# A change to a kernel

A Trainium2 kernel in Tile for eight cores. Each change is traced through the code before it is run; then its result is given, and at the end why.

## The inputs

From the reference program:

~~~python
D_MODEL = 4096
BATCH = 1
SEQ = 256
DEPTH = 1
MIX_WIDTH = 2 * D_MODEL
D_SSM = MIX_WIDTH // 2
SSM_HEADDIM = 64
SSM_HEADS = D_SSM // SSM_HEADDIM
SSM_GROUPS = 8
SSM_HEADS_PER_GROUP = SSM_HEADS // SSM_GROUPS
SSM_STATE = 128
SSM_CHUNK = 128
D_XBC = D_SSM + 2 * SSM_GROUPS * SSM_STATE
D_LRU = MIX_WIDTH - D_SSM
LRU_BLOCK = 256
LRU_HEADS = D_LRU // LRU_BLOCK
LRU_C = 8.0
CONV_WIDTH = 4
NORM_EPS = 1e-5
DEEPNORM_ALPHA = (2.0 * DEPTH) ** 0.25
DEEPNORM_BETA = (8.0 * DEPTH) ** -0.25
SPLIT_SIZES = (D_SSM, D_XBC, SSM_HEADS, D_LRU, D_LRU)
SPLIT_POINTS = tuple(int(v) for v in np.cumsum(SPLIT_SIZES)[:-1])
D_IN_PROJ = sum(SPLIT_SIZES)
kernel_name = "hymba_style_ssd_rglru_deepnorm"
_first_inputs = setup_float32
_narrow_inputs = setup_float32
~~~

The reference program's inputs, by name, type and shape, before any split over the cores:

~~~text
x: bfloat16 [1, 256, 4096]
w_in: bfloat16 [1, 4096, 18496]
ssd_conv_w: bfloat16 [1, 4, 6144]
ssd_conv_b: bfloat16 [1, 6144]
ssd_dt_bias: bfloat16 [1, 64]
ssd_a_log: bfloat16 [1, 64]
ssd_d: bfloat16 [1, 64]
ssd_norm_w: bfloat16 [1, 4096]
lru_conv_w: bfloat16 [1, 4, 4096]
lru_conv_b: bfloat16 [1, 4096]
lru_wa: bfloat16 [1, 16, 256, 256]
lru_ba: bfloat16 [1, 16, 256]
lru_wx: bfloat16 [1, 16, 256, 256]
lru_bx: bfloat16 [1, 16, 256]
lru_lambda: bfloat16 [1, 4096]
w_out: bfloat16 [1, 8192, 4096]
ln_g: bfloat16 [1, 4096]
ln_b: bfloat16 [1, 4096]
~~~

## The kernel

This version passes the check below. Parts that the changes do not touch are left out, as marked.

~~~python
import ml_dtypes
import numpy as np
import concourse.bass as bass
import concourse.tile as tile
from concourse import mybir
from concourse.libnrt import PhysicalAddress, get_dma_mask_from_physical, logical_to_physical_core_id
A = mybir.ActivationFunctionType
OP = mybir.AluOpType
BF = mybir.dt.bfloat16
F32 = mybir.dt.float32
ALL = ("core_a", "core_b", "hbm")
ALPHA = 2.0 ** 0.25
EPS = 1e-5
S = 256
KT = 32
GROUPS = [list(range(8))]
def input_shard_spec():
    return {
        "w_out": (None, None, ALL),
        "ssd_dt_bias": (None, ALL),
        "ssd_a_log": (None, ALL),
        "ssd_d": (None, ALL),
# ... lines 23 to 32 left out
    }
def _consts(nc):
    bf = ml_dtypes.bfloat16
    s = np.arange(128)[:, None]
# ... lines 37 to 53 left out
def kernel(tc: tile.TileContext, ins: dict, outs: list) -> None:
# ... lines 55 to 67 left out
    ):
        ident = cp.tile([128, 128], BF, name="ident")
        pid = nc.sync.partition_id()
        bc_off = pid * 128 + (pid % 2) * 896 + 4096
        def bank(name, tag, shape=(128, 512), dt_=F32):
            return po.tile(list(shape), dt_, name=name, tag=tag)
        xT = cp.tile([128, 16, S], BF, name="xT")
        xG = cp.tile([128, 16, S], BF, name="xG")
        ev_s = cp.tile([128, 8, 1024], BF, name="evs")
        ev_l = cp.tile([128, 8, 1024], BF, name="evl")
        stg = [cp.tile([128, 8, 2], F32, name=f"stg{h}") for h in range(2)]
        og = [cp.tile([128, 8, wd], BF, name=f"og{h}") for h, wd in enumerate((512, 256, 256))]
        bcx = cp.tile([128, 2, 256], BF, name="bcx")
        def xk(kt):
            return xT[:, kt, :] if kt < 16 else xG[:, kt - 16, :]
        xcs = [None] * 4
        def x_chunk(c, eng, split=1):
            t = rp.tile([128, 2, 512], BF, name="xc", tag="xc", bufs=2)
            w_ = 512 // split
            for i in range(split):
                eng.dma_start(out=t[:, :, i * w_:(i + 1) * w_],
                              in_=x[0, :, c * 512 + i * w_:c * 512 + (i + 1) * w_].rearrange("(h p) c -> p h c", p=128))
            xcs[c] = t
        with tc.collective(replica_groups=GROUPS, sems=9,
                           shared_outs=[ev_s[:], ev_l[:], stg[0][:], stg[1][:], og[0][:], og[1][:], og[2][:], bcx[:],
                                        xG[:]]) as cc, \
                tc.manual_schedule(engines={mybir.EngineType.Pool}):
            def gather(i, dst, src, pattern):
                inc = cc.remote_dma_broadcast_einops(dst, src, remote_sem=cc.sems[i], repeat=pattern)
                cc.wait_inc(cc.sems[i], inc, acquire=[dst])
            def place(arm):
                r = arm.logical % 8
                return r, [logical_to_physical_core_id(arm.logical - r + i, arm.node_id_4) for i in range(8)]
            def put(arm, phys, r, to, dst, src, sem):
                pa_ = PhysicalAddress.from_phys(phys[to], arm.node_id_4)
                cc.remote_dma(dst, src, remote_sem=cc.sems[sem], pid=pa_.pnc, routing_id=pa_.rid,
                              dma_engine_mask=get_dma_mask_from_physical(phys[r], phys[to]))
            def engines(phys, r, to):
                return bin(get_dma_mask_from_physical(phys[r], phys[to])).count("1")
            nc.scalar.dma_start(out=ident[:], in_=c_id[:, :])
            x_chunk(0, nc.scalar, 2)
            x_chunk(1, nc.scalar)
            depth = 4
            stream = []
            def load(dst, src):
                d = nc.sync.dma_start(out=dst, in_=src)
                stream.append(d.ins)
                if len(stream) > 16:
                    tc.add_manual_dep(d.ins, stream[-1 - depth].name,
                                      mybir.DependencyInfo(mybir.DependencyClass.Sync, mybir.DependencyReason.DATA),
                                      reason="bounded load queue")
            def w_block(c, off, split=1):
                t = wp.tile([128, 4, 512], BF, name="w", tag="w")
                n = 4 // split
                for i in range(split):
                    r0 = c * 512 + i * n * 128
                    load(
                        t[:, i * n:(i + 1) * n, :],
                        w_in[0, r0:r0 + n * 128, bass.ds(pid * 512 + off, 512)].rearrange("(k p) c -> p k c", p=128))
                return t
            def wo_block(b):
                t = wp.tile([128, 4, 512], BF, name="wo", tag="w")
                load(
                    t[:], w_out[0, b * 512:(b + 1) * 512, :].rearrange("(k p) c -> p k c", p=128))
                return t
            def bc_block(c, k0=0, k1=4, t=None):
                if t is None:
                    t = wp.tile([128, 4, 256], BF, name="wbc", tag="wbc", bufs=4)
                load(
                    t[:, k0:k1, :],
                    w_in[0, c * 512 + k0 * 128:c * 512 + k1 * 128, bass.ds(bc_off + 4096, 256)].rearrange(
                        "(k p) c -> p k c", p=128))
                return t
            prow = cp.tile([66, 128], BF, name="prow")
            dcol8 = cp.tile([8, 1], BF, name="dcol8")
            hb = cp.tile([128, 2, 8], BF, name="hb")
            cw, cb_ = ins["ssd_conv_w"], ins["ssd_conv_b"]
            def params_a(pid):
                dma = nc.gpsimd.dma_start
                for k in range(4):
                    dma(out=prow[k * 4:(k + 1) * 4, :],
                        in_=cw[0, k, bass.ds(pid * 512, 512)].rearrange("(j c) -> j c", c=128))
                off = pid * 128 + (pid % 2) * 896 + 4096
                for k in range(4):
                    dma(out=prow[16 + 2 * k:18 + 2 * k, :],
                        in_=cw[0, k, bass.ds(off, 256)].rearrange("(t c) -> t c", c=128))
                dma(out=prow[24:28, :], in_=cb_[0, bass.ds(pid * 512, 512)].rearrange("(j c) -> j c", c=128))
                dma(out=prow[28:30, :], in_=cb_[0, bass.ds(off, 256)].rearrange("(t c) -> t c", c=128))
            def params_b():
                dma = nc.gpsimd.dma_start
                dma(out=prow[30:34, :], in_=ins["ssd_norm_w"][0, :].rearrange("(j c) -> j c", c=128))
                dma(out=prow[34:50, :], in_=ins["lru_conv_w"][0, :, :].rearrange("k (j c) -> (k j) c", c=128))
                dma(out=prow[50:54, :], in_=ins["lru_conv_b"][0, :].rearrange("(j c) -> j c", c=128))
                dma(out=prow[54:58, :], in_=ins["lru_ba"][0, :, :].rearrange("h (j c) -> (h j) c", c=128))
                dma(out=prow[58:62, :], in_=ins["lru_bx"][0, :, :].rearrange("h (j c) -> (h j) c", c=128))
                dma(out=prow[62:66, :], in_=ins["lru_lambda"][0, :].rearrange("(j c) -> j c", c=128))
                dma(out=dcol8[:], in_=ins["ssd_d"][0, :].unsqueeze(1))
                dma(out=hb[:, 0, :], in_=ins["ssd_dt_bias"][0:1, :].to_broadcast([128, 8]))
                dma(out=hb[:, 1, :], in_=ins["ssd_a_log"][0:1, :].to_broadcast([128, 8]))
            wdt = cp.tile([128, KT, 8], BF, name="wdt")
            sel = cp.tile([24, 1024], BF, name="sel")
            e8 = cp.tile([8, 512], BF, name="e8")
            masks = cp.tile([128, 512 + 256], BF, name="masks")
            mask0 = masks[:, 0:512]
            cmask = masks[:, 512:768]
            lng = cp.tile([128, 2, 512], BF, name="lng")
            xres = cp.tile([128, 2, 512], BF, name="xres")
            wga = cp.tile([128, 2, 2, 256], BF, name="wga")
            wgx = cp.tile([128, 2, 2, 256], BF, name="wgx")
            params_b()
            wxs, wls, wzs, wbs = [], [], [], []
            for c in range(4):
                if c == 0:
                    t0 = wp.tile([128, 4, 512], BF, name="w", tag="w")
                    t1 = wp.tile([128, 4, 512], BF, name="w", tag="w")
                    t2 = wp.tile([128, 4, 512], BF, name="w", tag="w")
                    tb = None
                    for i in range(2):
                        def half(t, off):
                            load(t[:, 2 * i:2 * i + 2, :],
                                 w_in[0, i * 256:(i + 1) * 256, bass.ds(pid * 512 + off, 512)].rearrange(
                                     "(k p) c -> p k c", p=128))
                        half(t0, 4096)
                        tb = bc_block(0, 2 * i, 2 * i + 2, tb)
                        half(t1, 10304)
                        if i == 0:
                            xo = rp.tile([128, 2, 256], BF, name="xo", bufs=1)
                            load(xo[:], x[0, :, bass.ds(pid * 256 + 2048, 256)].rearrange("(h p) c -> p h c", p=128))
                        half(t2, 0)
                    wxs.append(t0)
                    wls.append(t1)
                    wzs.append(t2)
                    wbs.append(tb)
                    continue
                wxs.append(w_block(c, 4096))
                if c + 1 < 4:
                    x_chunk(c + 1, nc.sync)
                wbs.append(bc_block(c))
                wls.append(w_block(c, 10304))
                wzs.append(w_block(c, 0))
            load(wdt[:], w_in[0, :, bass.ds(pid * 8 + 10240, 8)].rearrange("(k p) c -> p k c", p=128))
            load(e8[:], c_e8[:, :])
            wbs += [bc_block(c) for c in range(4, 8)]
            load(sel[:], c_sel[:, :])
            load(masks[:], c_mk[:, :])
            wxs += [w_block(c, 4096) for c in range(4, 8)]
            wzs += [w_block(c, 0) for c in range(4, 8)]
            for h in range(2):
                load(wga[:, h], ins["lru_wa"][0, h].rearrange("(k p) c -> p k c", p=128))
                load(wgx[:, h], ins["lru_wx"][0, h].rearrange("(k p) c -> p k c", p=128))
            wls += [w_block(c, 10304) for c in range(4, 8)]
            wlg = [w_block(c, 14400) for c in range(8)]
            wo_tiles = [wo_block(b) for b in range(16)]
            load(xres[:], x[0, :, bass.ds(pid * 512, 512)].rearrange("(h p) c -> p h c", p=128))
            load(lng[:, 0, :], ins["ln_g"][0:1, :].to_broadcast([128, 512]))
            load(lng[:, 1, :], ins["ln_b"][0:1, :].to_broadcast([128, 512]))
            warm = cp.tile([128, 512], BF, name="warm")
            nc.vector.memset(warm[:], 0.0)
            wps = bank("wps", "t")
            for _ in range(6):
                nc.tensor.matmul(wps[:], lhsT=warm[:, 0:128], rhs=warm[:], start=True, stop=True, skip_group_check=True)
            ones = cp.tile([128, 1], BF, name="ones")
            nc.vector.memset(ones[:], 1.0 / 512.0)
            identf = cp.tile([128, 128], F32, name="identf")
            nc.vector.tensor_copy(identf[:], ident[:])
            mhalf = cp.tile([128, 2], F32, name="mhalf")
            nc.vector.memset(mhalf[:], -0.5)
            epsc = cp.tile([128, 1], F32, name="epsc")
            nc.vector.memset(epsc[:], EPS)
            ps_bc = bank("psbc", "b", (128, 2, 256))
            ps_x = [pa.tile([128, 2, 256], F32, name=f"psx{i}", tag="x") for i in range(2)]
            ps_lx = [pa.tile([128, 2, 256], F32, name=f"pslx{i}", tag="l") for i in range(2)]
            ps_z = [pa.tile([128, 2, 256], F32, name=f"psz{i}", tag="z") for i in range(2)]
            def transposes(c):
                tp = bank("tp", "t", (128, 4, 256), BF)
                for k in range(4):
                    for h in range(2):
                        nc.tensor.transpose(tp[:, k, h * 128:(h + 1) * 128], xcs[c][:, h, k * 128:(k + 1) * 128], ident[:])
                if c == 0:
                    for k in range(4):
                        (nc.vector.tensor_copy if k % 2 == 0 else nc.scalar.copy)(xT[:, k, :], tp[:, k, :])
                    return
                nc.vector.tensor_copy(xT[:, 4 * c:4 * c + 2, :], tp[:, 0:2, :])
                nc.scalar.copy(xT[:, 4 * c + 2:4 * c + 4, :], tp[:, 2:4, :])
            def mm2(ps, n, w_, kt):
                for j in range(n):
                    nc.tensor.matmul(ps[j // 2][:, j % 2, :], lhsT=w_[:, kt % 4, j * 128:(j + 1) * 128], rhs=xk(kt),
                                     start=kt == 0 and j % 2 == 0, stop=kt == KT - 1, skip_group_check=True)
            def projdt(kt):
                for h in range(2):
                    nc.tensor.matmul(ps_dt[:, h * 8:(h + 1) * 8], lhsT=xk(kt)[:, h * 128:(h + 1) * 128],
                                     rhs=wdt[:, kt, :], start=kt == 0 and h == 0, stop=kt == KT - 1,
                                     skip_group_check=True)
            pcol = cp.tile([128, 66], F32, name="pcol")
            dcol = cp.tile([128, 4], F32, name="dcol")
            def col(i):
                return pcol[:, i:i + 1]
            ea = kp.tile([128, 8], F32, name="ea")
            c8 = cp.tile([128, 4], F32, name="c8")
            transposes(0)
            for c in range(4):
                for k in range(4):
                    kt = 4 * c + k
                    mm2(ps_x, 4, wxs[c], kt)
                    mm2([ps_bc], 2, wbs[c], kt)
                    mm2(ps_lx, 4, wls[c], kt)
                    mm2(ps_z, 4, wzs[c], kt)
                    if k == 1 and c + 1 < 4:
                        transposes(c + 1)
                    if k == 2 and c == 0:
                        tpo = bank("tpo", "t", (128, 2, 256), BF)
                        for q in range(2):
                            for h in range(2):
                                nc.tensor.transpose(tpo[:, q, h * 128:(h + 1) * 128], xo[:, h, q * 128:(q + 1) * 128],
                                                    ident[:])
                        xown = kp.tile([128, 2, 256], BF, name="xown")
                        nc.vector.tensor_copy(xown[:], tpo[:])
# ... lines 285 to 291 left out
            for j in range(4):
                nc.tensor.matmul(dps[:, j:j + 1], lhsT=e8[:, j * 128:(j + 1) * 128], rhs=dcol8[:], start=j == 0,
                                 stop=j == 3, skip_group_check=True)
            nc.vector.tensor_copy(dcol[:], dps[:])
            nc.scalar.activation(ea[:], hb[:, 1, :], A.Exp)
            nc.scalar.activation(c8[:], pcol[:, 62:66], A.Softplus, scale=-1.0)
            nc.vector.tensor_scalar(out=c8[:], in0=c8[:], scalar1=-8.0, scalar2=None, op0=OP.mult)
            ps_dt = bank("psdt", "t")
            for kt in range(KT):
                projdt(kt)
            for kt in range(16, KT):
                mm2([ps_bc], 2, wbs[kt // 4], kt)
            with tc.manual_schedule(engines={mybir.EngineType.Activation}):
                dt = kp.tile([128, 2, 8], F32, name="dt")
                dtb = kp.tile([128, 2, 8], F32, name="dtb")
                nc.vector.tensor_tensor(out=dtb[:], in0=ps_dt[:, 0:16].rearrange("p (h r) -> p h r", h=2),
                                        in1=hb[:, 0, :].unsqueeze(1).to_broadcast([128, 2, 8]), op=OP.add)
                nc.scalar.activation(dt[:], dtb[:], A.Softplus)
                adt = kp.tile([128, 2, 8], F32, name="adt")
                nc.vector.scalar_tensor_tensor(out=adt[:], in0=dt[:], scalar=-1.0,
                                               in1=ea[:].unsqueeze(1).to_broadcast([128, 2, 8]), op0=OP.mult, op1=OP.mult)
                asp = kp.tile([128, 2, 3, 8], BF, name="asp")
                res1 = kp.tile([128, 2, 8], F32, name="res1")
                res2 = kp.tile([128, 2, 8], F32, name="res2")
# ... lines 316 to 319 left out
                nc.vector.tensor_copy(asp[:, :, 2, :], res2[:])
                aps = bank("aps", "t", (24, 256), BF)
                for h in range(2):
                    nc.tensor.transpose(aps[:, h * 128:(h + 1) * 128], asp[:, h].rearrange("p a b -> p (a b)"), ident[:])
                adtT = kp.tile([24, 256], BF, name="adtT")
                nc.vector.tensor_copy(adtT[:], aps[:])
                cv = kp.tile([128, 6, 256], F32, name="cv", tag="B6")
                xbc = kp.tile([128, 6, 256], BF, name="xbc")
                def conv(tiles):
                    for dst, src, wcol, bcol in tiles:
                        nc.scalar.activation(dst, src, A.Identity, scale=wcol(3), bias=bcol)
                    for d in (1, 2, 3):
                        for dst, src, wcol, _ in tiles:
                            nc.vector.scalar_tensor_tensor(out=dst[:, d:256], in0=src[:, 0:256 - d], scalar=wcol(3 - d),
                                                           in1=dst[:, d:256], op0=OP.mult, op1=OP.add)
                conv([(cv[:, 4 + t, :], ps_bc[:, t, :], lambda k, t=t: col(16 + k * 2 + t), col(28 + t))
                      for t in range(2)])
                nc.scalar.activation(xbc[:, 4:6, :], cv[:, 4:6, :], A.Silu)
                for arm in tc.SwitchCoreId([mybir.EngineType.Pool], n=512):
                    r, phys = place(arm)
                    odd = r % 2
                    put(arm, phys, r, r, bcx[:, odd, :], xbc[:, 4 + odd, :], 7)
                    put(arm, phys, r, r ^ 1, bcx[:, odd, :], xbc[:, 5 - odd, :], 7)
                    cc.wait_inc(cc.sems[7], engines(phys, r, r) + engines(phys, r ^ 1, r), acquire=[bcx[:]],
                                expected_ns=3000)
                for kt in range(16, KT):
                    mm2(ps_x, 4, wxs[kt // 4], kt)
                e0 = kp.tile([128, 8, 256], BF, name="e0", tag="e0")
                e1 = kp.tile([128, 8, 128], BF, name="e1", tag="e1")
                for q in range(4):
                    rps = bank("rps", "bt"[q % 2], (128, 2, 256))
                    for i in range(2):
                        nc.tensor.matmul(rps[:, i, :], lhsT=sel[:, (2 * q + i) * 128:(2 * q + i + 1) * 128], rhs=adtT[:],
                                         start=i == 0, stop=True, skip_group_check=True)
                    seg0 = rp.tile([128, 512], F32, name="seg0", tag="seg0")
                    nc.vector.tensor_tensor_scan(out=seg0[:], data0=rps[:].rearrange("p a b -> p (a b)"), data1=mask0,
                                                 initial=0.0, op0=OP.add, op1=OP.mult)
                    seg1 = rp.tile([128, 2, 128], F32, name="seg1", tag="seg1")
                    for i in range(2):
                        nc.vector.tensor_tensor_scan(out=seg1[:, i, :], data0=rps[:, i, 128:256], data1=mask0[:, 0:128],
                                                     initial=0.0, op0=OP.add, op1=OP.mult)
                    nc.scalar.activation(e0[:, 2 * q:2 * q + 2, :].rearrange("p a b -> p (a b)"), seg0[:], A.Exp)
                    nc.scalar.activation(e1[:, 2 * q:2 * q + 2, :], seg1[:], A.Exp)
                for j0 in (0, 2):
                    conv([(cv[:, j, :], ps_x[j // 2][:, j % 2, :], lambda k, j=j: col(k * 4 + j), col(24 + j))
                          for j in (j0, j0 + 1)])
                    nc.scalar.activation(xbc[:, j0:j0 + 2, :], cv[:, j0:j0 + 2, :], A.Silu)
                cbp = bank("cbp", "b")
                nc.tensor.matmul(cbp[:, 0:256], lhsT=bcx[:, 0, 0:128], rhs=bcx[:, 1, :], start=True, stop=True,
                                 skip_group_check=True)
                nc.tensor.matmul(cbp[:, 256:384], lhsT=bcx[:, 0, 128:256], rhs=bcx[:, 1, 128:256], start=False, stop=True,
                                 skip_group_check=True)
                cbm = kp.tile([128, 384], BF, name="cbm")
                nc.vector.tensor_tensor(out=cbm[:, 0:256], in0=cbp[:, 0:256], in1=cmask, op=OP.mult)
                nc.vector.tensor_tensor(out=cbm[:, 256:384], in0=cbp[:, 256:384], in1=cmask[:, 0:128], op=OP.mult)
                xtp = pa.tile([128, 2, 512], BF, name="xtp", tag="x")
                for h in range(2):
                    for j in range(4):
                        nc.tensor.transpose(xtp[:, h, j * 128:(j + 1) * 128], xbc[:, j, h * 128:(h + 1) * 128], ident)
                xdt = kp.tile([128, 2, 8, 64], BF, name="xdt")
# ... lines 380 to 382 left out
                m0 = kp.tile([128, 8, 256], BF, name="m0", tag="m0")
                m1 = kp.tile([128, 8, 128], BF, name="m1")
                for q in range(4):
                    r2 = slice(2 * q, 2 * q + 2)
                    nc.vector.tensor_tensor(out=m0[:, r2, :], in0=e0[:, r2, :],
                                            in1=cbm[:, 0:256].unsqueeze(1).to_broadcast([128, 2, 256]), op=OP.mult)
                    nc.vector.tensor_tensor(out=m1[:, r2, :], in0=e1[:, r2, :],
                                            in1=cbm[:, 256:384].unsqueeze(1).to_broadcast([128, 2, 128]), op=OP.mult)
                for kt in range(16, KT):
                    mm2(ps_z, 4, wzs[kt // 4], kt)
                sz = kp.tile([128, 4, 256], F32, name="sz", tag="sz")
                for i in range(2):
                    nc.scalar.activation(sz[:, 2 * i:2 * i + 2, :], ps_z[i][:], A.Silu)
                yg = kp.tile([128, 4, 256], F32, name="yg", tag="yg")
                sq = kp.tile([128, 4, 256], BF, name="sq", tag="sq")
                for j in range(4):
                    yps = pa.tile([128, 256], F32, name="yps", tag="x")
# ... lines 400 to 415 left out
                rstd = kp.tile([128, 2], F32, name="rstd")
                nc.vector.tensor_scalar(out=rstd[:], in0=msp[:], scalar1=EPS, scalar2=None, op0=OP.add)
                nc.gpsimd.tensor_tensor(out=rstd[:], in0=rstd[:], in1=mhalf[:], op=OP.pow)
                rsb = bank("rsb", "b", (128, 256))
                for h in range(2):
                    nc.tensor.matmul(rsb[:, h * 128:(h + 1) * 128], lhsT=rstd[:, h:h + 1].to_broadcast([128, 128]),
                                     rhs=identf[:], start=h == 0, stop=True, skip_group_check=True)
                mixs = kp.tile([128, 4, 256], BF, name="mixs", tag="mix")
                for j in range(4):
                    nc.vector.scalar_tensor_tensor(out=mixs[:, j, :], in0=yg[:, j, :], scalar=col(30 + j), in1=rsb[:],
                                                   op0=OP.mult, op1=OP.mult)
                for kt in range(16, KT):
                    mm2(ps_lx, 4, wls[kt // 4], kt)
                u32 = kp.tile([128, 4, 256], F32, name="u32")
                u = kp.tile([128, 4, 256], BF, name="u")
                for j0 in (0, 2):
                    conv([(u32[:, j, :], ps_lx[j // 2][:, j % 2, :], lambda k, j=j: col(34 + k * 4 + j), col(50 + j))
                          for j in (j0, j0 + 1)])
                    nc.scalar.copy(u[:, j0:j0 + 2, :], u32[:, j0:j0 + 2, :])
                gather(0, ev_s[:], mixs[:].rearrange("p a b -> p (a b)"), "R p f -> S p R f")
                gr = kp.tile([128, 4, 256], F32, name="gr")
                gi = kp.tile([128, 4, 256], F32, name="gi", tag="B6")
                for (wg, bias0, dst) in ((wga, 54, gr), (wgx, 58, gi)):
                    for h in range(2):
                        gp = pa.tile([128, 2, 256], F32, name="gp", tag="x")
                        for jo in range(2):
                            for ki in range(2):
                                nc.tensor.matmul(gp[:, jo, :], lhsT=wg[:, h, ki, jo * 128:(jo + 1) * 128],
                                                 rhs=u[:, 2 * h + ki, :], start=jo == 0 and ki == 0, stop=ki == 1,
                                                 skip_group_check=True)
                        for jo in range(2):
                            nc.scalar.activation(dst[:, 2 * h + jo, :], gp[:, jo, :], A.Sigmoid,
                                                 bias=col(bias0 + 2 * h + jo))
                ps_lg = [pa.tile([128, 2, 256], F32, name=f"pslg{i}", tag="z") for i in range(2)]
                for kt in range(KT):
                    mm2(ps_lg, 4, wlg[kt // 4], kt)
                aa = gr
                th = kp.tile([128, 4, 256], F32, name="th", tag="e0")
                for j in range(4):
                    nc.scalar.activation(th[:, j, :], gr[:, j, :], A.Tanh, scale=c8[:, j:j + 1])
                for j in range(4):
                    nc.scalar.activation(aa[:, j, :], gr[:, j, :], A.Exp, scale=c8[:, j:j + 1])
                q1 = kp.tile([128, 4, 256], F32, name="q1", tag="m0")
                hh = kp.tile([128, 4, 256], F32, name="hh", tag="yg")
                for i in range(2):
                    p2 = slice(2 * i, 2 * i + 2)
                    nc.scalar.activation(q1[:, p2, :], aa[:, p2, :], A.Square)
                    nc.vector.scalar_tensor_tensor(out=th[:, p2, :], in0=q1[:, p2, :], scalar=1.0, in1=th[:, p2, :],
                                                   op0=OP.add, op1=OP.mult)
                    nc.vector.tensor_tensor(out=gi[:, p2, :], in0=gi[:, p2, :], in1=u32[:, p2, :], op=OP.mult)
                for i in range(2):
                    p2 = slice(2 * i, 2 * i + 2)
                    nc.scalar.activation(th[:, p2, :], th[:, p2, :], A.Sqrt, scale=-1.0)
                    nc.vector.tensor_tensor(out=th[:, p2, :], in0=th[:, p2, :], in1=gi[:, p2, :], op=OP.mult)
                    for j in range(2 * i, 2 * i + 2):
                        nc.vector.tensor_tensor_scan(out=hh[:, j, :], data0=aa[:, j, :], data1=th[:, j, :],
                                                     initial=0.0, op0=OP.mult, op1=OP.add)
                slg = kp.tile([128, 4, 256], F32, name="slg", tag="sz")
                mixl = kp.tile([128, 4, 256], BF, name="mixl", tag="mix")
                for i in range(2):
                    nc.scalar.activation(slg[:, 2 * i:2 * i + 2, :], ps_lg[i][:], A.Silu)
                    nc.vector.tensor_tensor(out=mixl[:, 2 * i:2 * i + 2, :], in0=slg[:, 2 * i:2 * i + 2, :],
                                            in1=hh[:, 2 * i:2 * i + 2, :], op=OP.mult)
                gather(1, ev_l[:], mixl[:].rearrange("p a b -> p (a b)"), "R p f -> S p R f")
                segs = [(0, 0, 512), (1, 0, 256), (1, 256, 512)]
                ps_o = [pa.tile([128, 512], F32, name="pso0", tag="l"), pa.tile([128, 256], F32, name="pso1", tag="l"),
                        bank("pso2", "b", (128, 256))]
                def omm(sg, ev, half, R, j):
                    h, c0, c1 = segs[sg]
                    nc.tensor.matmul(ps_o[sg][:], lhsT=ev[:, R, j * 256 + h * 128:j * 256 + h * 128 + 128],
                                     rhs=wo_tiles[half * 8 + R][:, j, c0:c1], start=half == 0 and R == 0 and j == 0,
                                     stop=half == 1 and R == 7 and j == 3, skip_group_check=True)
                def send_to_rank0(sem, dst, src, rows):
                    for arm in tc.SwitchCoreId([mybir.EngineType.Pool, mybir.EngineType.SP], n=512):
                        r, phys = place(arm)
                        put(arm, phys, r, 0, dst[:, r, :], src, sem)
                        if r == 0:
                            cc.wait_inc(cc.sems[sem], sum(engines(phys, i, 0) for i in range(8)), acquire=[dst])
                            nc.sync.dma_start(out=rows, in_=dst)
                with tc.manual_schedule(engines={mybir.EngineType.DVE, mybir.EngineType.PE}):
                    BOTH = 4
# ... lines 497 to 500 left out
                    for h in range(2):
                        res = kp.tile([128, 512], F32, name=f"res_{h}", tag=("e1", "sq")[h])
                        mine = [sg for sg in range(3) if segs[sg][0] == h]
                        bs = kp.tile([128, len(mine), 6], F32, name=f"bs{h}")
# ... lines 505 to 517 left out
                        mv = kp.tile([128, 2], F32, name=f"mv{h}")
# ... lines 519 to 522 left out
                        gst = kp.tile([128, 2], F32, name=f"gst{h}")
# ... lines 524 to 526 left out
                        va = kp.tile([128, 2], F32, name=f"va{h}")
# ... lines 528 to 531 left out
                        for n, (c0, c1) in enumerate(pieces):
# ... lines 533 to 536 left out
                            ob = kp.tile([128, c1 - c0], BF, name=f"ob{h}{n}")
# ... lines 538 to 542 left out
~~~

## The check

Each version is built for the chip and then run in the instruction-level simulator with its race detector on. The run must end, and the outputs must be finite and agree with the reference within bounds. A version can fail by a data race, a semaphore race, a deadlock, NaN or inf, wrong values, a read of memory that it has not written, or a refusal by the build. The simulator fills memory that was never written with NaN and refuses most reads of bytes that still belong to an earlier tile. Tile gives a tile its slot at its first write; tiles of one tag take their slots in the order in which the code first writes them, while other ready work may be reordered; a deadlock over slots is found when the kernel is built.

## Change 1, to the kernel above

~~~diff
--- before.py
+++ after.py
@@ -106,7 +106,6 @@
                 return bin(get_dma_mask_from_physical(phys[r], phys[to])).count("1")
             nc.scalar.dma_start(out=ident[:], in_=c_id[:, :])
             x_chunk(0, nc.scalar, 2)
-            x_chunk(1, nc.scalar)
             depth = 4
             stream = []
             def load(dst, src):
@@ -180,7 +179,6 @@
                 if c == 0:
                     t0 = wp.tile([128, 4, 512], BF, name="w", tag="w")
                     t1 = wp.tile([128, 4, 512], BF, name="w", tag="w")
-                    t2 = wp.tile([128, 4, 512], BF, name="w", tag="w")
                     tb = None
                     for i in range(2):
                         def half(t, off):
@@ -191,12 +189,9 @@
                         tb = bc_block(0, 2 * i, 2 * i + 2, tb)
                         half(t1, 10304)
                         if i == 0:
-                            xo = rp.tile([128, 2, 256], BF, name="xo", bufs=1)
-                            load(xo[:], x[0, :, bass.ds(pid * 256 + 2048, 256)].rearrange("(h p) c -> p h c", p=128))
-                        half(t2, 0)
+                            x_chunk(1, nc.sync)
                     wxs.append(t0)
                     wls.append(t1)
-                    wzs.append(t2)
                     wbs.append(tb)
                     continue
                 wxs.append(w_block(c, 4096))
@@ -204,18 +199,21 @@
                     x_chunk(c + 1, nc.sync)
                 wbs.append(bc_block(c))
                 wls.append(w_block(c, 10304))
-                wzs.append(w_block(c, 0))
+                wzs.append(w_block(c - 1, 0))
+                if c == 1:
+                    xo = rp.tile([128, 2, 256], BF, name="xo", bufs=1)
+                    load(xo[:], x[0, :, bass.ds(pid * 256 + 2048, 256)].rearrange("(h p) c -> p h c", p=128))
             load(wdt[:], w_in[0, :, bass.ds(pid * 8 + 10240, 8)].rearrange("(k p) c -> p k c", p=128))
             load(e8[:], c_e8[:, :])
-            wbs += [bc_block(c) for c in range(4, 8)]
             load(sel[:], c_sel[:, :])
             load(masks[:], c_mk[:, :])
-            wxs += [w_block(c, 4096) for c in range(4, 8)]
-            wzs += [w_block(c, 0) for c in range(4, 8)]
+            wls += [w_block(c, 10304) for c in range(4, 8)]
+            wbs += [bc_block(c) for c in range(4, 8)]
             for h in range(2):
                 load(wga[:, h], ins["lru_wa"][0, h].rearrange("(k p) c -> p k c", p=128))
                 load(wgx[:, h], ins["lru_wx"][0, h].rearrange("(k p) c -> p k c", p=128))
-            wls += [w_block(c, 10304) for c in range(4, 8)]
+            wxs += [w_block(c, 4096) for c in range(4, 8)]
+            wzs += [w_block(c, 0) for c in range(3, 8)]
             wlg = [w_block(c, 14400) for c in range(8)]
             wo_tiles = [wo_block(b) for b in range(16)]
             load(xres[:], x[0, :, bass.ds(pid * 512, 512)].rearrange("(h p) c -> p h c", p=128))
@@ -237,16 +235,21 @@
             ps_bc = bank("psbc", "b", (128, 2, 256))
             ps_x = [pa.tile([128, 2, 256], F32, name=f"psx{i}", tag="x") for i in range(2)]
             ps_lx = [pa.tile([128, 2, 256], F32, name=f"pslx{i}", tag="l") for i in range(2)]
-            ps_z = [pa.tile([128, 2, 256], F32, name=f"psz{i}", tag="z") for i in range(2)]
             def transposes(c):
+                if c == 0:
+                    for g in range(2):
+                        tp = bank("tp0", "t", (128, 2, 256), BF) if g == 0 else pa.tile([128, 2, 256], BF, name="tp0", tag="z")
+                        for k in range(2):
+                            for h in range(2):
+                                nc.tensor.transpose(tp[:, k, h * 128:(h + 1) * 128],
+                                                    xcs[0][:, h, (2 * g + k) * 128:(2 * g + k + 1) * 128], ident[:])
+                        nc.vector.tensor_copy(xT[:, 2 * g, :], tp[:, 0, :])
+                        nc.scalar.copy(xT[:, 2 * g + 1, :], tp[:, 1, :])
+                    return
                 tp = bank("tp", "t", (128, 4, 256), BF)
                 for k in range(4):
                     for h in range(2):
                         nc.tensor.transpose(tp[:, k, h * 128:(h + 1) * 128], xcs[c][:, h, k * 128:(k + 1) * 128], ident[:])
-                if c == 0:
-                    for k in range(4):
-                        (nc.vector.tensor_copy if k % 2 == 0 else nc.scalar.copy)(xT[:, k, :], tp[:, k, :])
-                    return
                 nc.vector.tensor_copy(xT[:, 4 * c:4 * c + 2, :], tp[:, 0:2, :])
                 nc.scalar.copy(xT[:, 4 * c + 2:4 * c + 4, :], tp[:, 2:4, :])
             def mm2(ps, n, w_, kt):
@@ -265,16 +268,18 @@
             ea = kp.tile([128, 8], F32, name="ea")
             c8 = cp.tile([128, 4], F32, name="c8")
             transposes(0)
+            ps_z = [pa.tile([128, 2, 256], F32, name=f"psz{i}", tag="z") for i in range(2)]
             for c in range(4):
                 for k in range(4):
                     kt = 4 * c + k
                     mm2(ps_x, 4, wxs[c], kt)
                     mm2([ps_bc], 2, wbs[c], kt)
                     mm2(ps_lx, 4, wls[c], kt)
-                    mm2(ps_z, 4, wzs[c], kt)
+                    if c > 0:
+                        mm2(ps_z, 4, wzs[c - 1], kt - 4)
                     if k == 1 and c + 1 < 4:
                         transposes(c + 1)
-                    if k == 2 and c == 0:
+                    if k == 0 and c == 2:
                         tpo = bank("tpo", "t", (128, 2, 256), BF)
                         for q in range(2):
                             for h in range(2):
@@ -300,6 +305,8 @@
             for kt in range(KT):
                 projdt(kt)
             for kt in range(16, KT):
+                mm2(ps_lx, 4, wls[kt // 4], kt)
+            for kt in range(16, KT):
                 mm2([ps_bc], 2, wbs[kt // 4], kt)
             with tc.manual_schedule(engines={mybir.EngineType.Activation}):
                 dt = kp.tile([128, 2, 8], F32, name="dt")
@@ -323,31 +330,10 @@
                     nc.tensor.transpose(aps[:, h * 128:(h + 1) * 128], asp[:, h].rearrange("p a b -> p (a b)"), ident[:])
                 adtT = kp.tile([24, 256], BF, name="adtT")
                 nc.vector.tensor_copy(adtT[:], aps[:])
-                cv = kp.tile([128, 6, 256], F32, name="cv", tag="B6")
-                xbc = kp.tile([128, 6, 256], BF, name="xbc")
-                def conv(tiles):
-                    for dst, src, wcol, bcol in tiles:
-                        nc.scalar.activation(dst, src, A.Identity, scale=wcol(3), bias=bcol)
-                    for d in (1, 2, 3):
-                        for dst, src, wcol, _ in tiles:
-                            nc.vector.scalar_tensor_tensor(out=dst[:, d:256], in0=src[:, 0:256 - d], scalar=wcol(3 - d),
-                                                           in1=dst[:, d:256], op0=OP.mult, op1=OP.add)
-                conv([(cv[:, 4 + t, :], ps_bc[:, t, :], lambda k, t=t: col(16 + k * 2 + t), col(28 + t))
-                      for t in range(2)])
-                nc.scalar.activation(xbc[:, 4:6, :], cv[:, 4:6, :], A.Silu)
-                for arm in tc.SwitchCoreId([mybir.EngineType.Pool], n=512):
-                    r, phys = place(arm)
-                    odd = r % 2
-                    put(arm, phys, r, r, bcx[:, odd, :], xbc[:, 4 + odd, :], 7)
-                    put(arm, phys, r, r ^ 1, bcx[:, odd, :], xbc[:, 5 - odd, :], 7)
-                    cc.wait_inc(cc.sems[7], engines(phys, r, r) + engines(phys, r ^ 1, r), acquire=[bcx[:]],
-                                expected_ns=3000)
-                for kt in range(16, KT):
-                    mm2(ps_x, 4, wxs[kt // 4], kt)
                 e0 = kp.tile([128, 8, 256], BF, name="e0", tag="e0")
                 e1 = kp.tile([128, 8, 128], BF, name="e1", tag="e1")
                 for q in range(4):
-                    rps = bank("rps", "bt"[q % 2], (128, 2, 256))
+                    rps = bank("rps", "t", (128, 2, 256))
                     for i in range(2):
                         nc.tensor.matmul(rps[:, i, :], lhsT=sel[:, (2 * q + i) * 128:(2 * q + i + 1) * 128], rhs=adtT[:],
                                          start=i == 0, stop=True, skip_group_check=True)
@@ -360,10 +346,72 @@
                                                      initial=0.0, op0=OP.add, op1=OP.mult)
                     nc.scalar.activation(e0[:, 2 * q:2 * q + 2, :].rearrange("p a b -> p (a b)"), seg0[:], A.Exp)
                     nc.scalar.activation(e1[:, 2 * q:2 * q + 2, :], seg1[:], A.Exp)
-                for j0 in (0, 2):
-                    conv([(cv[:, j, :], ps_x[j // 2][:, j % 2, :], lambda k, j=j: col(k * 4 + j), col(24 + j))
-                          for j in (j0, j0 + 1)])
-                    nc.scalar.activation(xbc[:, j0:j0 + 2, :], cv[:, j0:j0 + 2, :], A.Silu)
+                cv = kp.tile([128, 6, 256], F32, name="cv", tag="B6")
+                xbc = kp.tile([128, 6, 256], BF, name="xbc")
+                def conv(tiles, after):
+                    for dst, src, wcol, bcol in tiles:
+                        nc.scalar.activation(dst, src, A.Identity, scale=wcol(3), bias=bcol)
+                    for n in range(0, len(tiles), 2):
+                        for d in (1, 2, 3):
+                            for dst, src, wcol, _ in tiles[n:n + 2]:
+                                nc.vector.scalar_tensor_tensor(out=dst[:, d:256], in0=src[:, 0:256 - d],
+                                                               scalar=wcol(3 - d), in1=dst[:, d:256], op0=OP.mult,
+                                                               op1=OP.add)
+                        after(n)
+                u32 = kp.tile([128, 4, 256], F32, name="u32", tag="u32")
+                u = kp.tile([128, 4, 256], BF, name="u")
+                conv([(u32[:, j, :], ps_lx[j // 2][:, j % 2, :], lambda k, j=j: col(34 + k * 4 + j), col(50 + j))
+                      for j in range(4)],
+                     lambda n: nc.scalar.copy(u[:, n:n + 2, :], u32[:, n:n + 2, :]))
+                conv([(cv[:, 4 + t, :], ps_bc[:, t, :], lambda k, t=t: col(16 + k * 2 + t), col(28 + t))
+                      for t in range(2)],
+                     lambda n: nc.scalar.activation(xbc[:, 4:6, :], cv[:, 4:6, :], A.Silu))
+                for arm in tc.SwitchCoreId([mybir.EngineType.Pool], n=512):
+                    r, phys = place(arm)
+                    odd = r % 2
+                    put(arm, phys, r, r, bcx[:, odd, :], xbc[:, 4 + odd, :], 7)
+                    put(arm, phys, r, r ^ 1, bcx[:, odd, :], xbc[:, 5 - odd, :], 7)
+                    cc.wait_inc(cc.sems[7], engines(phys, r, r) + engines(phys, r ^ 1, r), acquire=[bcx[:]],
+                                expected_ns=3000)
+                gr = kp.tile([128, 4, 256], F32, name="gr")
+                gi = kp.tile([128, 4, 256], F32, name="gi", tag="m0")
+                for (wg, bias0, dst) in ((wga, 54, gr), (wgx, 58, gi)):
+                    for h in range(2):
+                        gp = pa.tile([128, 2, 256], F32, name="gp", tag="l")
+                        for jo in range(2):
+                            for ki in range(2):
+                                nc.tensor.matmul(gp[:, jo, :], lhsT=wg[:, h, ki, jo * 128:(jo + 1) * 128],
+                                                 rhs=u[:, 2 * h + ki, :], start=jo == 0 and ki == 0, stop=ki == 1,
+                                                 skip_group_check=True)
+                        for jo in range(2):
+                            nc.scalar.activation(dst[:, 2 * h + jo, :], gp[:, jo, :], A.Sigmoid,
+                                                 bias=col(bias0 + 2 * h + jo))
+                aa = gr
+                th = kp.tile([128, 4, 256], F32, name="th", tag="yg")
+                for j in range(4):
+                    nc.scalar.activation(th[:, j, :], gr[:, j, :], A.Tanh, scale=c8[:, j:j + 1])
+                for j in range(4):
+                    nc.scalar.activation(aa[:, j, :], gr[:, j, :], A.Exp, scale=c8[:, j:j + 1])
+                q1 = kp.tile([128, 4, 256], F32, name="q1", tag="sz")
+                hh = kp.tile([128, 4, 256], F32, name="hh", tag="u32")
+                for i in range(2):
+                    p2 = slice(2 * i, 2 * i + 2)
+                    nc.scalar.activation(q1[:, p2, :], aa[:, p2, :], A.Square)
+                    nc.vector.scalar_tensor_tensor(out=th[:, p2, :], in0=q1[:, p2, :], scalar=1.0, in1=th[:, p2, :],
+                                                   op0=OP.add, op1=OP.mult)
+                    nc.vector.tensor_tensor(out=gi[:, p2, :], in0=gi[:, p2, :], in1=u32[:, p2, :], op=OP.mult)
+                for i in range(2):
+                    p2 = slice(2 * i, 2 * i + 2)
+                    nc.scalar.activation(th[:, p2, :], th[:, p2, :], A.Sqrt, scale=-1.0)
+                    nc.vector.tensor_tensor(out=th[:, p2, :], in0=th[:, p2, :], in1=gi[:, p2, :], op=OP.mult)
+                    for j in range(2 * i, 2 * i + 2):
+                        nc.vector.tensor_tensor_scan(out=hh[:, j, :], data0=aa[:, j, :], data1=th[:, j, :],
+                                                     initial=0.0, op0=OP.mult, op1=OP.add)
+                for kt in range(16, KT):
+                    mm2(ps_x, 4, wxs[kt // 4], kt)
+                conv([(cv[:, j, :], ps_x[j // 2][:, j % 2, :], lambda k, j=j: col(k * 4 + j), col(24 + j))
+                      for j in range(4)],
+                     lambda n: nc.scalar.activation(xbc[:, n:n + 2, :], cv[:, n:n + 2, :], A.Silu))
                 cbp = bank("cbp", "b")
                 nc.tensor.matmul(cbp[:, 0:256], lhsT=bcx[:, 0, 0:128], rhs=bcx[:, 1, :], start=True, stop=True,
                                  skip_group_check=True)
@@ -388,7 +436,7 @@
                                             in1=cbm[:, 0:256].unsqueeze(1).to_broadcast([128, 2, 256]), op=OP.mult)
                     nc.vector.tensor_tensor(out=m1[:, r2, :], in0=e1[:, r2, :],
                                             in1=cbm[:, 256:384].unsqueeze(1).to_broadcast([128, 2, 128]), op=OP.mult)
-                for kt in range(16, KT):
+                for kt in range(12, KT):
                     mm2(ps_z, 4, wzs[kt // 4], kt)
                 sz = kp.tile([128, 4, 256], F32, name="sz", tag="sz")
                 for i in range(2):
@@ -424,52 +472,10 @@
                 for j in range(4):
                     nc.vector.scalar_tensor_tensor(out=mixs[:, j, :], in0=yg[:, j, :], scalar=col(30 + j), in1=rsb[:],
                                                    op0=OP.mult, op1=OP.mult)
-                for kt in range(16, KT):
-                    mm2(ps_lx, 4, wls[kt // 4], kt)
-                u32 = kp.tile([128, 4, 256], F32, name="u32")
-                u = kp.tile([128, 4, 256], BF, name="u")
-                for j0 in (0, 2):
-                    conv([(u32[:, j, :], ps_lx[j // 2][:, j % 2, :], lambda k, j=j: col(34 + k * 4 + j), col(50 + j))
-                          for j in (j0, j0 + 1)])
-                    nc.scalar.copy(u[:, j0:j0 + 2, :], u32[:, j0:j0 + 2, :])
                 gather(0, ev_s[:], mixs[:].rearrange("p a b -> p (a b)"), "R p f -> S p R f")
-                gr = kp.tile([128, 4, 256], F32, name="gr")
-                gi = kp.tile([128, 4, 256], F32, name="gi", tag="B6")
-                for (wg, bias0, dst) in ((wga, 54, gr), (wgx, 58, gi)):
-                    for h in range(2):
-                        gp = pa.tile([128, 2, 256], F32, name="gp", tag="x")
-                        for jo in range(2):
-                            for ki in range(2):
-                                nc.tensor.matmul(gp[:, jo, :], lhsT=wg[:, h, ki, jo * 128:(jo + 1) * 128],
-                                                 rhs=u[:, 2 * h + ki, :], start=jo == 0 and ki == 0, stop=ki == 1,
-                                                 skip_group_check=True)
-                        for jo in range(2):
-                            nc.scalar.activation(dst[:, 2 * h + jo, :], gp[:, jo, :], A.Sigmoid,
-                                                 bias=col(bias0 + 2 * h + jo))
                 ps_lg = [pa.tile([128, 2, 256], F32, name=f"pslg{i}", tag="z") for i in range(2)]
                 for kt in range(KT):
                     mm2(ps_lg, 4, wlg[kt // 4], kt)
-                aa = gr
-                th = kp.tile([128, 4, 256], F32, name="th", tag="e0")
-                for j in range(4):
-                    nc.scalar.activation(th[:, j, :], gr[:, j, :], A.Tanh, scale=c8[:, j:j + 1])
-                for j in range(4):
-                    nc.scalar.activation(aa[:, j, :], gr[:, j, :], A.Exp, scale=c8[:, j:j + 1])
-                q1 = kp.tile([128, 4, 256], F32, name="q1", tag="m0")
-                hh = kp.tile([128, 4, 256], F32, name="hh", tag="yg")
-                for i in range(2):
-                    p2 = slice(2 * i, 2 * i + 2)
-                    nc.scalar.activation(q1[:, p2, :], aa[:, p2, :], A.Square)
-                    nc.vector.scalar_tensor_tensor(out=th[:, p2, :], in0=q1[:, p2, :], scalar=1.0, in1=th[:, p2, :],
-                                                   op0=OP.add, op1=OP.mult)
-                    nc.vector.tensor_tensor(out=gi[:, p2, :], in0=gi[:, p2, :], in1=u32[:, p2, :], op=OP.mult)
-                for i in range(2):
-                    p2 = slice(2 * i, 2 * i + 2)
-                    nc.scalar.activation(th[:, p2, :], th[:, p2, :], A.Sqrt, scale=-1.0)
-                    nc.vector.tensor_tensor(out=th[:, p2, :], in0=th[:, p2, :], in1=gi[:, p2, :], op=OP.mult)
-                    for j in range(2 * i, 2 * i + 2):
-                        nc.vector.tensor_tensor_scan(out=hh[:, j, :], data0=aa[:, j, :], data1=th[:, j, :],
-                                                     initial=0.0, op0=OP.mult, op1=OP.add)
                 slg = kp.tile([128, 4, 256], F32, name="slg", tag="sz")
                 mixl = kp.tile([128, 4, 256], BF, name="mixl", tag="mix")
                 for i in range(2):
~~~

### Trace

1. Hunks in order.
 - `x_chunk(1, nc.scalar)` goes; the c == 0 loads lose `t2` and `xo` and gain `x_chunk(1, nc.sync)` (tags "w", "xc").
 - For c = 1..3 the z load becomes `w_block(c - 1, 0)`; `xo` is loaded at c == 1.
 - The later loads become wls 4-7, wbs 4-7, wga/wgx, wxs 4-7, wzs 3-7.
 - `transposes(0)` uses two half tiles, one in PSUM tag "t" and one in tag "z"; the `ps_z` tiles are declared after it.
 - The z matmuls lag by four kt; the `tpo` block moves to c == 2, k == 0.
 - The second half of `ps_lx` moves in front of `ps_bc`.
 - `rps` is only in tag "t"; `conv` takes `after`; the LRU chain moves ahead of the SSD chain with new tags (gi "m0", th "yg", q1 "sz", hh "u32", gp "l").
 - The z tail becomes `range(12, KT)`; the old LRU text is deleted.

2. Do the z indices still cover K once? `mm2(ps_z, 4, wzs[c - 1], kt - 4)` runs for c = 1..3. Trip kt = 4 uses kt' = 0, wzs[0], with start for j = 0 and 2. Trip kt = 9 uses kt' = 5, wzs[1], weight index 1. Trip kt = 15 uses kt' = 11, wzs[2], index 3. The tail runs 12..31 with `wzs[kt // 4]`, that is wzs[3]..wzs[7], and stop at 31. The list is appended as blocks 0, 1, 2 and then `range(3, 8)`, so eight entries stand at their own indices. All 32 steps occur once.

3. Can the "w" slots deadlock? The write order is x0, l0, x1, l1, z0, x2, l2, z1, x3, l3, z2, l4-7, x4-7, z3-7, lg0-7, wo0-15. The matmuls take x0/l0 at c = 0, x1/l1/z0 at c = 1, x2/l2/z1 at c = 2, x3/l3/z2 at c = 3, then l4-7, x4-7, z3-7, lg. The release order equals the write order by groups of at most three during the first half, a smaller head group than the old one's. The pool's `bufs` is in the omitted lines, but the old code also held three of these blocks per chunk. The tail lg, wo is unchanged.

4. Other loads share the SP queue. The "wbc" tag has four slots: bc4 waits for bc0, which c = 0 finishes using. It stands after l4-7 in the queue, and `ps_lx` 16..31 comes before the second `ps_bc` loop, so nothing in front of bc4 needs bc4. `projdt(16)` needs xG, hence xo; xo is queued in c == 1, before wdt and before l4-7. The second-half blocks therefore never stand in front of what feeds xG.

5. "xc" has two slots. Chunk 0 is on the scalar queue, chunk 1 on SP, chunk 2 in c == 1 waits for `transposes(0)`, and chunk 3 in c == 2 waits for `transposes(1)` at c = 0, k = 1. That transposition needs chunk 1, queued inside i == 0, ahead of chunk 3. `xcs[1]` is set once, because c == 0 executes `continue`. No cycle arises.

6. PSUM tag "z": `tp0` for g = 1 is first, then psz0, psz1 (first written at c = 1), then pslg0/1. With two slots psz1 takes the `tp0` slot after `nc.vector.tensor_copy` and `nc.scalar.copy` have read it, and those copies depend only on the transposes. Do stale written bits hurt? The `start` matmul at kt' = 0, j = 0 or 2 clears the bank's bits, as the Trainium skill's PSUM page states for `first_mm`; j = 1 and 3 then overwrite. For g = 0, 1 the copies write xT 0, 1 and 2, 3, all four columns. Transpose outputs are BF from BF input, so dtype agrees.

7. PSUM tags "b" and "t": `ps_bc` now stays live through the exponent section. Would an `rps` in "b" wait on it? The line is `bank("rps", "t", ...)` for all four q, so each waits only for the scans of the one before. `aps` in "t" is freed by the adtT copy. `cbp` in "b" comes after the `ps_bc` conv has read it.

8. PSUM tag "l": pslx0, pslx1, four gp, pso0, pso1. gp 0 waits for the pslx0 readers: four Identity activations and the n = 0 group of DVE steps. Its matmuls need u, copied by `after(n)` from u32, with no need of another "l" tile. gp 2 waits for the sigmoids of gp 0. Tag "x" is now psx0/1, xtp, yps. Neither order bends back on itself.

9. Activation is held in written order. It reads: Softplus, eight Exps, four Identity on `ps_lx`, two copies to u, two Identity on `ps_bc`, Silu, eight Sigmoids, Tanh, Exp, Square, Sqrt, then the `ps_x` Identities and Silus, then z. Each entry's producer needs only earlier Activation work: the Sigmoids need u, the Sqrts need th from Square, and the `ps_x` matmuls need wxs. None needs a later activation. Closed.

10. SBUF tags, first writer and last reader.
 - "m0": gi, 4*256*4 = 4096 B, last read by the `th * gi` multiply; then m0, 8*256*2 = 4096 B.
 - "yg": th, last read by the scans, then yg.
 - "sz": q1, read by the th step, then sz, then slg.
 - "u32": u32, then hh. Both `gi * u32` multiplies lie in the first i loop, and hh's first write in the second, so no read of u32 follows hh in the code.
 - "B6": cv alone.
 Every later tile waits on reads that do not depend on it. Sizes match the earlier tenants, so no space grows.

11. `conv` with `after`: for four tiles n = 0 handles tiles 0, 1 with d = 1..3 and then copies u[0:2]; n = 2 handles 2, 3. For `ps_bc` n = 0 only, giving Silu on xbc 4:6. For `ps_x` xbc[0:2] and [2:4]. The defaults `j=j`, `t=t` keep the columns. All six xbc rows are written before their readers; the puts read rows 4 and 5 only, disjoint from the later writes. Each DVE step has one PSUM tensor input, which suits the PSUM page's limit.

12. Does the moved LRU read anything late? wga/wgx are loaded before wxs, c8 and pcol are made before the block, and gr is overwritten by Exp only after the Tanh loop. hh survives until mixl, with no other "u32" tile. ps_lg still exists before slg.

13. Pool order: the xG gather (its line is among the omitted 285-291), the exchange on `sems[7]`, the pow for rstd, gather 0, gather 1. The sequence and the semaphore counts are unchanged; the exchange waits for the Silu of xbc 4:6, which needs nothing from Pool after it.

14. Forecast: no fault follows from the printed lines. The riskiest new access is hh in u32's slot, closed by both `in1=u32[:, p2, :]` reads standing in the loop before the scans; next is `tp0` sharing "z" with `ps_z`, closed by the copies to xT. What remains is the omitted lines and the unseen `bufs`. The version is expected to pass.

Verdict before the run: it passes the check (chance of passing: 86 in 100).

### Result

The version passed the check.

## Why change 1 passed

A near version deadlocked:

~~~text
concourse.bass_interp.DeadlockException: Deadlock detected!
Tile rps_788 (needed by I-789, InstMatmult from kernel.py::338) is waiting for a slot of tag 'b' of pool 'one' (bufs=1); all of that tag's slots are held by psbc_305.
Tile rps_818 (needed by I-819, InstMatmult from kernel.py::338) is waiting for a slot of tag 't' of pool 'one' (bufs=1); all of that tag's slots are held by rps_798.
Tile pslg0_2700 (needed by I-2702, InstMatmult from kernel.py::257) is waiting for a slot of tag 'z' of pool 'acc' (bufs=2); all of that tag's slots are held by psz0_328, psz1_329.
[cut]
~~~

From that version to this one:

~~~diff
--- before.py
+++ after.py
@@ -334,5 +334,5 @@
                 e1 = kp.tile([128, 8, 128], BF, name="e1", tag="e1")
                 for q in range(4):
-                    rps = bank("rps", "bt"[q % 2], (128, 2, 256))
+                    rps = bank("rps", "t", (128, 2, 256))
                     for i in range(2):
                         nc.tensor.matmul(rps[:, i, :], lhsT=sel[:, (2 * q + i) * 128:(2 * q + i + 1) * 128], rhs=adtT[:],
~~~

The place most likely to break was the one-slot PSUM tag "b". Change 1 puts the exponent loop before the convolution of `ps_bc`, so `ps_bc` holds that slot until the Identity activations and the DVE steps have read it. Activation is under `tc.manual_schedule`, so it runs in written order: the Exps on `seg0` and `seg1` now stand before those Identities.

The passing line is `rps = bank("rps", "t", (128, 2, 256))`. All four `rps` tiles follow `aps` in "t", and each waits only for readers of its predecessor.

The near version kept `"bt"[q % 2]`. Its q = 0 tile needed "b"; the message states that `rps_788` waits for a slot held by `psbc_305`. That slot opens after the Identities on `ps_bc`, which follow the Exps, which need the scans of this same `rps`: a cycle. The line on `rps_818` and `rps_798`, likely q = 3 and q = 1, and the `pslg0_2700` line are likely consequences.

In the earlier kernel the same alternation was safe because `conv` on `ps_bc` stood before the loop.

The rule, from code and message: a tile cannot take a slot whose release lies behind work that depends on that tile, here the Exps through `seg0` and `seg1`, on an engine held in written order. Tile found it while building, so no program reached a chip.

The trace in hindsight. Step 7 decided it: it asked whether an `rps` in "b" would wait on `ps_bc` and closed that with the right line; step 9 gave the Activation order that makes the alternative a cycle, though neither step joined the two.

Step 8 is false in "four Identity activations" as readers of pslx0: `ps_lx[j // 2]` gives pslx0 only j = 0 and 1, so two. Its conclusion stands.

Step 14 ranked hh in the "u32" slot as riskiest; the near run shows tag "b" was the tight place. Step 3 left the "w" `bufs` open, and steps 4 and 13 rested on the left-out xG gather; the pass settles both for the simulator.

To carry over. When a PSUM reader is moved later on an engine kept in written order, check each tile that wants the same one-slot tag: if work that depends on that tile, directly or through other tiles, now precedes the moved reader on that engine, the slot is never freed.
